# A change to a kernel

A Trainium2 kernel in raw Bass. Each change is traced through the code before it is run; then its result is given, and at the end why.

## The inputs

From the reference program:

~~~python
D_MODEL = 1024
BATCH = 1
SEQ = 128
DEPTH = 1
DEC_BATCH = 1
DEC_SEQ = 256
PAST_LEN = 128
GRID_W = 64
EPS = 1e-6
N_MOD = 6
A_HEADS = 8
A_HEAD_DIM = 64
A_V_DIM = 2 * A_HEAD_DIM
A_QK_W = A_HEADS * 2 * A_HEAD_DIM
A_V_W = A_HEADS * A_V_DIM
Q_BLOCK = 128
ROPE_BASE = 10000.0
S_INNER = 2 * D_MODEL
S_HEADDIM = 64
S_HEADS = S_INNER // S_HEADDIM
S_GROUPS = 4
S_HPG = S_HEADS // S_GROUPS
S_STATE = 128
S_CONV = 3
S_CHUNK = 128
S_CONV_CH = S_INNER + 2 * S_GROUPS * S_STATE
N_EXPERTS = 16
EC_FACTOR = 2
D_FF = 2 * D_MODEL
IN_SIZES = (A_QK_W, A_QK_W, A_V_W, S_INNER, S_CONV_CH, 2 * S_HEADS, 2 * D_MODEL)
IN_SPLIT = tuple(sum(IN_SIZES[:i + 1]) for i in range(len(IN_SIZES) - 1))
IN_WIDTH = sum(IN_SIZES)
kernel_name = 'hybrid_diffattn_ssd_ec_diffusion_step'
~~~

The reference program's inputs, by name, type and shape:

~~~text
x_prompt: float32 [1, 128, 1024]
x_sample: float32 [1, 256, 1024]
cache_k: float32 [1, 1, 128, 8, 128]
cache_v: float32 [1, 1, 128, 8, 128]
state_ssd: float32 [1, 1, 2, 32, 64, 128]
c: float32 [1, 1024]
c_ctx: float32 [1024]
w_ada: float32 [1, 1024, 6144]
b_ada: float32 [1, 6144]
g_pre_mix: float32 [1, 1024]
g_post_mix: float32 [1, 1024]
g_pre_ffn: float32 [1, 1024]
g_post_ffn: float32 [1, 1024]
w_in: float32 [1, 1024, 10304]
lam_q1: float32 [1, 64]
lam_k1: float32 [1, 64]
lam_q2: float32 [1, 64]
lam_k2: float32 [1, 64]
w_subln: float32 [1, 128]
conv_w: float32 [1, 3, 3072]
conv_b: float32 [1, 3072]
dt_bias: float32 [1, 2, 32]
a_log: float32 [1, 2, 32]
d_skip: float32 [1, 32]
w_ssd_norm: float32 [1, 2048]
w_o_attn: float32 [1, 1024, 1024]
w_o_ssd: float32 [1, 2048, 1024]
w_out: float32 [1, 1024, 1024]
w_router: float32 [1, 1024, 16]
w_gate: float32 [1, 16, 1024, 2048]
w_up: float32 [1, 16, 1024, 2048]
w_down: float32 [1, 16, 2048, 1024]
~~~

## The kernel

This version passes the check below. Parts that the changes do not touch are left out, as marked.

~~~python
import math
from contextlib import ExitStack
import numpy as np
import concourse.bass as bass
from concourse import mybir
F32 = mybir.dt.float32
U32 = mybir.dt.uint32
ALU = mybir.AluOpType
ACT = mybir.ActivationFunctionType
AX = mybir.AxisListType
P = 128
NT = 3
NTOK = NT * P
D = 1024
KT = D // P
EPS = 1e-6
CW = 512
A_HEADS, A_HD, A_VD = 8, 64, 128
S_INNER, S_HEADS, S_HD, S_GROUPS, S_STATE = 2048, 32, 64, 4, 128
# ... lines 20 to 30 left out
FF_SLOTS = 6
C_ID, C_ON, C_TF, C_TB, C_COS, C_SIN, C_IO, C_END = 0, 128, 256, 384, 512, 768, 1024, 1026
HEAD_ORDER = np.arange(P).reshape(2, 2, 2, A_HD // 4).transpose(0, 2, 1, 3).reshape(P)
ADA_ORDER = (0, 2, 1, 3, 4, 5, 6, 7, 8, 9, 10, 11)
V_A, V_B, V_DT, V_AL, V_DS, V_END = 0, 96, 209, 273, 337, 369
def mixer_chunks():
    todo = [(("ada", n), "w_ada", ADA_ORDER[n] * CW, 0, slot) for n, slot in enumerate("abde")]
    ring = [(("x", 4), "w_in", B0, 0), (("x", 5), "w_in", C0, 0)]
# ... lines 39 to 46 stand in the diff
        return ("ada", n), "w_ada", ADA_ORDER[n] * CW, 0, slot
    todo += [w_in("v", 0, 2), w_in("v", 1, 3), w_in("q", 0, 0), w_in("k", 0, 1), w_in("ga", 0, 2), ada(4), ada(5)]
    todo += [w_in("q", 1, 0), ada(6), w_in("k", 1, 1), ada(7), w_in("ga", 1, 2), ada(8), ada(9)]
    todo += [(("o_attn", 0), "w_o_attn", 0, 0, 0), ada(10)]
    todo += [(("out", 0), "w_out", 0, 0, 2), (("o_attn", 1), "w_o_attn", CW, 0, 3), (("out", 1), "w_out", CW, 0, 1)]
    todo += [ada(11, "c")]
    return todo
MIXER_CHUNKS = mixer_chunks()
# ... lines 55 to 73 left out
def lay_out_weights(inputs):
# ... lines 75 to 82 left out
    for e in range(NE):
        for c in range(EC):
# ... lines 85 to 93 left out
            elif c < 8:
                block = (gate, up)[u % 2][e][:, u // 2 * D + q * CW:u // 2 * D + (q + 1) * CW]
            elif not e:
# ... lines 97 to 108 left out
    half, nf = A_HD // 2, A_HD // 4
# ... lines 110 to 121 left out
class Count:
    def __init__(self, eng, sem):
        self.eng, self.sem, self.n = eng, sem, 0
    def do(self, ins):
        self.n += 1
        return ins.then_inc(self.sem, 1)
    def settle(self):
        self.eng.wait_ge(self.sem, self.n)
def build(nc, t_in, t_out, consts, scratch):
    ctx = ExitStack()
    with ctx:
        arena = ctx.enter_context(nc.sbuf_tensor("arena", [P, 53184], F32))
        psum = ctx.enter_context(nc.psum_tensor("psum", [P, 8, 512], F32))
        sems = {}
        def sem(name):
            if name not in sems:
                sems[name] = ctx.enter_context(nc.semaphore(name))
            return sems[name]
        def at(kib, *shape):
            n = int(np.prod(shape))
            off = int(kib * 256)
            assert off + n <= 53184, (kib, shape)
            v = arena[:, off:off + n]
            if len(shape) == 1:
                return v
            names = "abcd"[:len(shape)]
            return v.rearrange(f"p ({' '.join(names)}) -> p {' '.join(names)}",
                               **{k: s for k, s in zip(names[1:], shape[1:])})
        slots = [at(16 * s, KT, CW) for s in range(FF_SLOTS)]
# ... lines 151 to 171 left out
        free_after_ssd = sm[0]
# ... lines 173 to 179 left out
        mergedT = at(122, KT, NTOK)
        x_cm = at(32, KT, NTOK)
        rdiag = at(44, NT, P)
        cond_t = at(45.5, 32)
        x_sq = at(46, KT, NTOK)
        x_sum = at(60, NTOK)
        raw2 = at(32, 2, PAD + 2)
# ... lines 187 to 203 stand in the diff
        csT = at(152.25, 2, NT, P)
# ... lines 205 to 210 stand in the diff
        oTa = at(178, A_HEADS, NTOK)
        gaT = at(190, KT, NTOK)
        rope_raw = at(64, 2, 2 * P)
        rope_tmp = at(66, 2 * P)
        rope_partner = at(67, 2, 2 * P)
        prob = at(71, 2, 2, NTOK)
        amix = at(77, 2, NTOK)
# ... lines 218 to 220 left out
        proj_tmp = at(86, 2, NTOK)
# ... lines 222 to 224 left out
        wr, wr_scaled = at(free_after_ssd, KT, NE), at(free_after_ssd + 0.5, 2, KT, NE)
        wr_shift, wr_bias = at(free_after_ssd + 1.5, 2, KT, NE), at(free_after_ssd + 2.5, 2, NE)
        l_bias = at(free_after_ssd + 2.625, 2, NE)
        lg, affin = at(free_after_ssd + 2.75, NT, NE), at(free_after_ssd + 3, NT, NE)
        l_max, l_sum = at(free_after_ssd + 3.25, 4), at(free_after_ssd + 3.375, 4)
        affT = at(free_after_ssd + 3.5, NTOK)
# ... lines 231 to 257 left out
        weight_slot = {0: slots[0], 1: slots[1], 2: slots[2], 3: slots[3], "a": slots[4], "b": at(134, KT, CW),
# ... lines 259 to 262 left out
        chunk_no = {c[0]: n for n, c in enumerate(MIXER_CHUNKS)}
        chunk_slot = [c[4] for c in MIXER_CHUNKS]
        slot_load = [chunk_slot[:n].count(s_) for n, s_ in enumerate(chunk_slot)]
        last_in_slot = [max([m for m in range(n) if chunk_slot[m] == s_], default=None) for n, s_ in enumerate(chunk_slot)]
        AT = {}
        units = [(g, t) for g in range(S_GROUPS) for t in range(NT)]
# ... lines 269 to 274 left out
        NA = len(pairs)
# ... lines 276 to 311 left out
        def _(pe):
            n_p, n_x, n_f, n_t = [0], [0], [0], [0]
            x_ring = [4, 4, 0]
            AT["chunk_end"] = {}
            def p_written():
                pe.wait_ge(sem("p_free"), n_p[0])
            def x_written():
                pe.wait_ge(sem("x_free"), n_x[0])
            def p_bank(k=1):
                n = n_p[0]
                n_p[0] += k
                if n + k > 4:
                    pe.wait_ge(sem("p_free"), n + k - 4)
                return psum[:, n % 4] if k == 1 else None
            def p_done(mm):
                mm.then_inc(sem("p_ready"), 1)
# ... lines 328 to 332 left out
                    pe.wait_ge(sem("x_free"), n - size + 1)
# ... lines 334 to 337 left out
            def x_done(mm):
                mm.then_inc(sem("x_ready"), 1)
            def chunk(*key):
                n = chunk_no[key]
                slot = chunk_slot[n]
                pe.wait_ge(sem(f"w_in_slot{slot}"), 16 * (slot_load[n] + 1))
                return weight_slot[slot]
            def chunk_used(key, signal="p_ready", value=None):
                AT["chunk_end"][chunk_no[key]] = (signal, n_p[0] if value is None else value)
# ... lines 347 to 412 left out
            def first_tile(ct, half):
                w = weight_slot[0]
                if not half:
                    pe.wait_ge(sem("p_free"), first_n + ct - 3)
# ... lines 417 to 424 left out
            pe.wait_ge(sem("w_in_slot0"), 16)
# ... lines 426 to 453 left out
            pe.wait_ge(sem("p_free"), dt_at)
# ... lines 455 to 501 left out
            def back_to_cm(u):
                pe.wait_ge(sem("yn_ready"), u + 1)
                transposes([y1[:, u % 2, c * P:(c + 1) * P] for c in range(4)])
                cm_at.append(n_x[0])
            cm_at = []
            for u, (g, t) in enumerate(units):
# ... lines 508 to 513 left out
                if u + 1 < len(units):
                    inner_products(u + 1)
                side(second)
                if t == 0:
                    for d in range(2):
                        pe.wait_ge(sem("xdec_ready"), 4 * g + d + 1)
                        pe.wait_ge(sem("x_free"), btm_at)
                        b = x_bank()
                        mm = pe.matmul(b[:, :], BTM[:, 0, g * P:(g + 1) * P], xdec[:, d, :], start=True, stop=True)
                        x_done(mm)
                        AT.setdefault("st", []).append(n_x[0])
                if t == 1:
                    for d in range(2):
                        pe.wait_ge(sem("xdec_ready"), 4 * g + 2 + d + 1)
                        b = x_bank()
                        mm = pe.matmul(b[:, :], BTM[:, 1 + d, g * P:(g + 1) * P], xdec[:, d, :],
                                       start=True, stop=True)
                        x_done(mm)
                    hT1_at = n_x[0]
                for item in others:
                    side(item)
                if u:
                    back_to_cm(u - 1)
                pe.wait_ge(sem("m_ready"), u + 1)
                b = x_bank()
                AT.setdefault("y", []).append(n_x[0])
                for h in range(S_HPG):
                    o = b[:, h * S_HD:(h + 1) * S_HD]
                    xh = xTM[:, t, h * S_HD:(h + 1) * S_HD]
                    mm = pe.matmul(o, mbuf[:, u % 2, h, :], xh, start=True, stop=True)
                x_done(mm)
                if t:
                    if t == 1:
                        pe.wait_ge(sem("x_free"), hT1_at)
                        for d in range(2):
                            pe.wait_ge(sem(f"h0_in_d{d}_{g % 2}"), 16 * (g // 2 + 1))
                    for d in range(2):
                        fresh = (t == 1) == (d == 0)
                        b = x_bank()
                        mm = pe.matmul(b[:, :], BC[:, 4 + g, TOK[t]:TOK[t] + P],
# ... lines 554 to 581 stand in the diff
                    pe.wait_ge(sem("f_free"), n_f[0])
                n_f[0] += 1
                b = psum[:, 4]
                if kind == "ada":
                    ada(n, b).then_inc(sem("f_ready"), 1)
                    chunk_used((kind, n), "f_ready", n_f[0])
                    ada_at.append(("f_free", n_f[0]))
                else:
                    key = (kind, n // 4)
                    w = chunk(*key)
# ... lines 592 to 595 left out
                    if n % 4 == 3:
                        chunk_used(key, "f_ready", n_f[0])
                if kind in ("q", "k"):
                    ropes.append(n_f[0])
                    AT["qk_last"] = n_f[0]
            ropes = []
            x_ring_is(5, 3)
# ... lines 603 to 608 stand in the diff
                    fill(("q", "k")[t], 0)
            AT["v"] = n_p[0]
            assert n_p[0] % 2 == 0
            AT["attn"] = n_p[0]
            pe.wait_ge(sem("p_free"), AT["v"])
            pe.wait_ge(sem("rope_done"), 2)
            aT_at, o_at = [], []
            def key_blocks(t):
                return [(0, 0)] if t == 0 else [(b_, b_ + 1) for b_ in range(3)]
            def scores(i):
                h, t = pairs[i]
                k0, kn = (0, P) if t == 0 else (P, NTOK)
                n = n_p[0]
                AT.setdefault("scores", []).append(n)
                if t == 1:
                    pe.wait_ge(sem("rope_done"), 2 * h + 2)
                p_bank(2)
                for m in range(2):
                    r = slice(m * A_HD, (m + 1) * A_HD)
                    mm = pe.matmul(psum[:, (n + m) % 4, 0:kn], qT[r, h, t * P:(t + 1) * P],
                                   kT[r, h, k0:k0 + kn], start=True, stop=True)
                    p_done(mm)
            def out_of_attn(ct, ks):
                w = chunk("o_attn", ct // 4)
                for k in ks:
                    mm = pe.matmul(psum[:, o_bank[ct], 0:NTOK], w[:, k, ct % 4 * P:(ct % 4 + 1) * P], oTa[:, k, :],
# ... lines 635 to 640 left out
            for i in range(NA + 2):
# ... lines 642 to 645 left out
                if 1 <= i <= NA:
# ... lines 647 to 649 left out
                    aT_at.append(n_x[0])
                if i in middle:
                    fill(*middle[i])
                if i == NA:
                    AT["attn_end"] = n_p[0]
                if i >= NA:
                    ct = i - NA
                    n = n_p[0]
                    p_bank()
                    o_bank[ct] = n % 4
                    pe.wait_ge(sem("x_free"), o_at[NA - 4])
                    out_of_attn(ct, range(KT - 1))
                if 1 <= i <= NA:
                    h, t = pairs[i - 1]
                    pe.wait_ge(sem("x_free"), aT_at[i - 1])
# ... lines 665 to 701 left out
            pe.wait_ge(sem("merged_ready"), 2 * KT)
# ... lines 703 to 711 left out
                        pe.wait_ge(sem("x_free"), x2_at[t, k // 4])
# ... lines 713 to 787 left out
            pe.wait_ge(sem("p_free"), n_p[0] - 1)
            first_half_at = n_x[0]
            pe.wait_ge(sem("x_free"), first_half_at)
# ... lines 791 to 825 left out
            def combine(g, half):
# ... lines 827 to 832 left out
                for n, t in enumerate(TILES):
                    bank = combine_banks(g)[half][n]
# ... lines 835 to 840 left out
            def first_expert():
# ... lines 842 to 848 left out
                for c in range(EC):
# ... lines 850 to 865 left out
                    if c < 8:
                        j, up = c // 2, c % 2
                        bank, src, k0 = 2 * up + j % 2, x_in, 0
                        if not up:
                            pe.wait_ge(sem("h_done"), j + 1)
                    else:
                        j, up = (c - 8) // 2, c % 2
                        bank, src, k0 = 5 + j, hT, KT * up
# ... lines 874 to 970 left out
            def into_last_hidden(up):
                e = NE - 1
                w = unit(6 * e + 3 + up)
                for k in range(KT):
# ... lines 975 to 978 left out
                    for q in range(2):
                        mm = pe.matmul(psum[HALF * q:HALF * (q + 1), hidden_banks(e, 1)[up], :], xe[:, k, :],
# ... lines 981 to 1019 left out
        def _(sp):
            sp.dma_start(x_cm.rearrange("p k n -> p (k n)"), t_in["x_cm"]).then_inc(sem("x_in"), 16)
            sp.dma_start(vecs, t_in["vectors"]).then_inc(sem("vec_in"), 16)
            def used(*key):
                name, value = AT["chunk_end"][chunk_no[key]]
                sp.wait_ge(sem(name), value)
            def load_first(half, name):
                sp.dma_start(slots[0][:, 4 * half:4 * half + 4].rearrange("p k n -> p (k n)"),
                             mixer_w[chunk_no["x", 4], :, 4 * half * CW:4 * (half + 1) * CW]).then_inc(sem(name), 16)
            for n in range(NM - 1):
                slot, m = chunk_slot[n], last_in_slot[n]
                if n == chunk_no["ada", 2]:
                    load_first(0, "w_in_slot0")
# ... lines 1033 to 1040 stand in the diff
                sp.dma_start(weight_slot[slot].rearrange("p k n -> p (k n)"), mixer_w[n]).then_inc(sem(f"w_in_slot{slot}"), 16)
                if n == chunk_no["x", 5]:
                    sp.dma_start(lam_in.rearrange("p a d -> p (a d)"), t_in["lam"]).then_inc(sem("lam_in"), 16)
                    sp.dma_start(dt_w.rearrange("p k n -> p (k n)"), dt_cols).then_inc(sem("dtw_in"), 16)
                    sp.dma_start(cst[:, C_TF:C_END], consts[:, C_TF:C_END]).then_inc(sem("const_rest"), 16)
            def load(n, s):
                sp.dma_start(slots[s].rearrange("p k n -> p (k n)"), expert_w[n // EC, n % EC // 2, :, n % 2])\
                  .then_inc(sem(f"ff_slot{s}"), 16)
            def load_early(c, dst, k0, n=None):
                n_ = dst.shape[1]
                n = c if n is None else n
                sp.dma_start(dst.rearrange("p k n -> p (k n)"), expert_w[n // EC, n % EC // 2, :, n % 2, k0 * CW:(k0 + n_) * CW])\
                  .then_inc(sem(f"ff_early{c}"), 16)
            def chunk_used_up(c):
                if c >= 8 and c % 2:
                    sp.wait_ge(sem(f"d_ready{(c - 8) // 2}"), 1)
                elif c % 2:
                    sp.wait_ge(sem("gu_ready"), c // 2 + 1)
                else:
                    sp.wait_ge(sem("ff_used"), c // 2 + 1)
            def unit_used_up(m):
                e, u = divmod(m, 6)
                if e == NE - 1 and u == 2:
                    sp.wait_ge(sem("down_half"), e)
                elif u < 4:
                    sp.wait_ge(sem("up_ready" if u % 2 else "gate_ready"), 2 * e - 1 + u // 2)
                else:
                    sp.wait_ge(sem("down_ready" if u == 5 else "down_half"), e)
            used("o_attn", 0)
            load(1, 0)
            sp.wait_ge(sem("x_ready"), AT["aT_last"])
# ... lines 1072 to 1074 left out
            sp.wait_ge(sem("attn_over"), 1)
            load(6, 5)
            sp.dma_start(early_7.rearrange("p k n -> p (k n)"), mixer_w[NM - 1]).then_inc(sem("w_in_slotc"), 16)
# ... lines 1078 to 1083 left out
            sp.wait_ge(sem("xnew_ready"), 6)
# ... lines 1085 to 1089 left out
            sp.wait_ge(sem("x_free"), AT["routed"])
# ... lines 1091 to 1106 left out
            for m in range(FIRST_PAIR, 6 * NE):
                p, _ = pair_place(m)
                unit_used_up(m - 3)
                if m < 6 * NE - 3:
                    sp.dma_start(slot_pairs[p], expert_w[m // 6, m % 6]).then_inc(sem(f"ff_pair{p}"), 16)
# ... lines 1112 to 1122 left out
            for n, t in enumerate(TILES[:2]):
                sp.wait_ge(sem("out_ready"), n + 1)
                sp.dma_start(t_out["xs"][0, (t - 1) * P:t * P, :], x[:, t, :]).then_inc(sem("x_stored"), 16)
            for h in range(2):
                sp.wait_ge(sem("out_ready"), NT + h)
                sp.dma_start(t_out["xp"][0][:, h * CW:(h + 1) * CW], x[:, 0, h * CW:(h + 1) * CW]).then_inc(sem("x_stored"), 16)
            sp.wait_ge(sem("x_stored"), 16 * (NT + 1))
        n_store = [0]
        @block.gpsimd
        def _(pool):
            pool.memset(stat[:, 40:43], -0.5).then_inc(sem("pool_const"), 1)
            pool.wait_ge(sem("pool_const"), 1)
            def power(out, src, waits):
                pool.wait_ge(sem(waits[0]), waits[1])
                pool.tensor_tensor(out, src, stat[:, 40:41], ALU.pow).then_inc(sem("pow_done"), 1)
            def store(dst, src, waits):
                pool.wait_ge(sem(waits[0]), waits[1])
                n_store[0] += 1
                pool.dma_start(dst, src).then_inc(sem("stored"), 16)
            pool.wait_ge(sem("ms_ready"), 1)
            pool.tensor_tensor(stat[:, 0:3], stat[:, 4:7], stat[:, 40:43], ALU.pow).then_inc(sem("rstd_ready"), 1)
            pool.wait_ge(sem("x_free"), AT["csT"])
            pool.dma_start(scratch.rearrange("d t h l -> h d t l"), csT[0:32]).then_inc(sem("csT_out"), 16)
            pool.wait_ge(sem("csT_out"), 16)
            def load_cs(n):
                g, t = units[n // 2]
# ... lines 1149 to 1153 left out
            def load_h0(g):
                for d in range(2):
                    pool.dma_start(h0T[:, g % 2, d, :], t_in["h0_cm"][d, g]).then_inc(sem(f"h0_in_d{d}_{g % 2}"), 16)
# ... lines 1157 to 1161 left out
            def product(u):
                pool.wait_ge(sem("w_ready"), u + 1)
                pool.wait_ge(sem("e_ready"), u + 1)
                if u >= 2:
                    pool.wait_ge(sem("x_ready"), AT["y"][u - 2])
                pool.tensor_tensor(mbuf[:, u % 2], ebuf[:, 2 * (u % 2)], ebuf[:, 2 * (u % 2) + 1], ALU.mult)\
                    .then_inc(sem("m_ready"), 1)
                if u + 2 < len(units):
# ... lines 1170 to 1172 left out
            for u, (g, t) in enumerate(units):
                if u:
                    y_power(u - 1)
                if t == 0:
                    if g + 1 < S_GROUPS:
                        load_h0(g + 1)
                    for d in range(2):
                        store(t_out["state"][d, g], st_out[:, d], ("x_free", AT["st"][2 * g + d]))
# ... lines 1181 to 1186 stand in the diff
            store(t_out["v"][0, 0].rearrange("s h d -> s (h d)"), vT[:, 0, :], ("p_free", AT["v"]))
            for i in range(NA - 5):
                power(stat[:, 12 + i % 4:13 + i % 4], stat[:, 16 + i % 4:17 + i % 4], ("oms_ready", i + 1))
            for p0 in range(0, P, 16):
                d0 = int(HEAD_ORDER[p0])
                store(t_out["k"][d0:d0 + 16], kT[p0:p0 + 16, :, 0:P], ("f_free", AT["qk_last"]))
            for i in range(NA - 5, NA):
                power(stat[:, 12 + i % 4:13 + i % 4], stat[:, 16 + i % 4:17 + i % 4], ("oms_ready", i + 1))
            pool.wait_ge(sem("p_ready"), AT["scores"][-1])
# ... lines 1196 to 1201 left out
            pool.wait_ge(sem("x_ready"), AT["routed"])
# ... lines 1203 to 1211 left out
        def _(act):
            n_p, n_t, n_c = [0], [0], [0]
            use_of_conv = []
            def p_take():
                n = n_p[0]
                n_p[0] += 1
                act.wait_ge(sem("p_ready"), n + 1)
                return psum[:, n % 4]
            def p_free(ins):
                return ins.then_inc(sem("p_free"), 1)
# ... lines 1222 to 1227 left out
            act.activation(cond_t[:, 0:16], vec_a[:, 80:96], ACT.Tanh, scale=0.5).then_inc(sem("cond_t"), 1)
# ... lines 1229 to 1231 left out
            def ada(j):
                b = p_take()
                if j >= 2:
                    act.wait_ge(sem("x_ready"), AT["ada_x"][j - 2])
                p_free(act.activation(mod_rows[:, j % 2, :], b[:, :], ACT.Copy))
# ... lines 1237 to 1243 left out
            def conv_in(i, ch):
# ... lines 1245 to 1250 left out
                act.wait_ge(sem("p_free"), n_p[0])
# ... lines 1252 to 1262 left out
            def z_tanh(g, t, n):
                act.wait_ge(sem("p_free"), n)
                t_write()
                act.activation(th, zs2[:, g % 2, t, :], ACT.Tanh).then_inc(sem("t_ready"), 1)
# ... lines 1267 to 1288 left out
            for q in range(2):
                rows = slice(64 * q, 64 * q + 64)
                b = p_take()
                p_free(act.activation(dtT[rows], b[rows, 0:NTOK], ACT.Copy))
# ... lines 1293 to 1304 left out
            def distances(u):
                g, t = units[u]
                for d in range(2):
                    n = 2 * u + d
                    act.wait_ge(sem(f"cs_in{n % 4}"), 16 * (n // 4 + 1))
                    for h in range(S_HPG):
                        e_ = ebuf[:, n % 4, h, :]
                        last = act.activation(e_, e_, ACT.Identity, scale=-1.0,
                                              bias=cs[:, t, 32 * d + 8 * g + h:32 * d + 8 * g + h + 1])
                    last.then_inc(sem("d_ready"), 1)
            def decays(u):
                g, t = units[u]
                act.wait_ge(sem("far_ready"), u + 1)
                e_ = ebuf[:, 2 * (u % 2)].rearrange("p h l -> p (h l)")
                act.activation(e_, e_, ACT.Exp, scale=-1.0).then_inc(sem("e_ready"), 1)
                act.wait_ge(sem("x_free"), AT["cb"][u])
                for h in range(S_HPG):
                    last = act.activation(ebuf[:, 2 * (u % 2) + 1, h, :], cbm[:, u % 2, 0, :], ACT.Copy,
                                          scale=dt[:, t, 8 * g + h:8 * g + h + 1])
# ... lines 1324 to 1326 left out
            decays(0)
            items([("z", 0, 2)])
            distances(1)
            for u, (g, t) in enumerate(units):
                if u + 1 < len(units):
                    decays(u + 1)
                items(beside(g, t))
                if u + 2 < len(units):
# ... lines 1335 to 1347 stand in the diff
                act.wait_ge(sem("f_ready"), n_f[0])
                b = psum[:, 4]
                if kind in ("q", "k"):
                    i = n_rope[0]
                    n_rope[0] += 1
                    if i >= 2:
                        act.wait_ge(sem("rope_done"), i - 1)
                    act.activation((qT if kind == "q" else kT)[:, n, 0:P], b[:, 0:P], ACT.Copy)
                    act.activation(rope_raw[:, i % 2, :], b[:, P:NTOK], ACT.Copy).then_inc(sem("f_free"), 1)
                    act.wait_ge(sem("f_free"), n_f[0])
                    for p0 in range(0, P, 32):
                        p1 = p0 ^ 32
                        last = act.activation(rope_partner[p0:p0 + 32, i % 2, :], rope_raw[p1:p1 + 32, i % 2, :], ACT.Copy)
                    last.then_inc(sem("partner_ready"), 1)
                    return
                elif kind == "ga":
                    last = act.activation(gaT[:, n, :], b[:, 0:NTOK], ACT.Tanh, scale=0.5)
                else:
                    act.wait_ge(sem("x_ready"), AT["ada_x"][n - 2])
                    last = act.activation(mod_rows[:, n % 2, :], b[:, :], ACT.Copy)
                last.then_inc(sem("f_free"), 1)
            act.wait_ge(sem("merged_ready"), KT)
            for j in range(2):
                for t in range(NT):
                    b = p_take()
                    vb = 0 if t == 0 else t + 1
                    p_free(act.activation(vT[:, vb, j * CW:(j + 1) * CW], b[:, :], ACT.Copy))
                    if j and t < 2:
                        filled(("q", "k")[t], 0)
            def exps(i):
# ... lines 1378 to 1381 left out
                for m in range(2):
                    b = p_take()
                    p_free(act.activation(prob[:, i % 2, m, 0:kn], b[:, 0:kn], ACT.Exp, scale=A_HD ** -0.5,
# ... lines 1385 to 1393 left out
            for i in range(KT):
                b = p_take()
                if i >= 2:
                    act.wait_ge(sem("merged_ready"), KT + i - 1)
                p_free(act.activation(proj_tmp[:, i % 2, :], b[:, 0:NTOK], ACT.Copy, scale=0.5))
            def y_square(t, j):
                if t != TILES[0]:
                    act.wait_ge(sem("p_free"), n_p[0] - 1)
                b = p_take()
# ... lines 1403 to 1413 left out
            act.wait_ge(sem("x_free"), AT["oTa"])
# ... lines 1415 to 1440 left out
            def diagonals(n):
# ... lines 1442 to 1444 left out
                for q in range(4):
                    act.activation(diag[:, n % 2, q, :], ident, ACT.Copy,
                                   scale=gpost[:, KT + 4 * j + q, cnd:cnd + 1]).then_inc(sem("diag2_ready"), 1)
# ... lines 1448 to 1454 left out
            for j in range(4):
                act.wait_ge(sem("gu_ready"), j + 1)
                act.wait_ge(sem("h_done"), j + 1)
                act.activation(sg[:, j % 2, :], psum[:, j % 2, 0:2 * P], ACT.Silu).then_inc(sem("sg_ready"), 1)
# ... lines 1459 to 1462 left out
            for e in range(1, NE):
# ... lines 1464 to 1466 left out
                for u in range(2):
# ... lines 1468 to 1470 left out
                    act.activation(sg_wide, psum[:, hidden_banks(e, u)[0], :], ACT.Silu).then_inc(sem("sg_wide_ready"), 1)
# ... lines 1472 to 1487 left out
        def _(dve):
            c = Count(dve, sem("dve_step"))
            n_x, n_t, n_c = [0], [0], [0]
            x_ring = [4, 4, 0]
            z_at = {}
            def x_take():
                n = n_x[0]
                n_x[0] += 1
                dve.wait_ge(sem("x_ready"), n + 1)
# ... lines 1497 to 1499 left out
                return ins.then_inc(sem("x_free"), 1)
            def link(ins):
                c.do(ins)
                c.settle()
            def x_settle():
                dve.wait_ge(sem("x_free"), n_x[0])
# ... lines 1506 to 1566 left out
            dve.wait_ge(sem("x_ready"), n_x[0])
# ... lines 1568 to 1636 left out
            dve.wait_ge(sem("x_ready"), n_x[0])
            dve.tensor_tensor(tmp_a, t_tot, cs, ALU.subtract).then_inc(sem("cs_ready"), 1)
# ... lines 1639 to 1689 left out
            for u, (g, t) in enumerate(units):
                hd = slice(S_HPG * g, S_HPG * (g + 1))
                if t == 0:
                    for tt in range(NT):
                        b = x_take()
                        x_free(dve.tensor_copy(xTM[:, tt, :], b[:, :]))
# ... lines 1696 to 1698 left out
                if t == 1:
                    masked(u + 1)
                    for d in range(2):
# ... lines 1702 to 1704 left out
                        link(dve.tensor_tensor(hT1[:, d].rearrange("p (h e) -> p h e", e=S_HD),
                                               h0T[:, g % 2, d].rearrange("p (h e) -> p h e", e=S_HD),
                                               wide(e_tot[:, tt, 32 * d + 8 * g:32 * d + 8 * g + 8], S_HD), ALU.mult))
                        x_free(dve.tensor_tensor(hT1[:, d], hT1[:, d], b[:, :], ALU.add))
                if u + 1 < len(units):
# ... lines 1710 to 1712 left out
                if t != 1 and u + 1 < len(units):
# ... lines 1714 to 1716 left out
                if u + 1 < len(units):
                    weights(u + 1)
                if t == 0:
                    for d in range(2):
# ... lines 1721 to 1723 left out
                        x_free(dve.tensor_copy(st_out[:, d, :], b[:, :]))
# ... lines 1725 to 1729 left out
                yv = y1[:, u % 2, :]
                yh = yv.rearrange("p (h e) -> p h e", e=S_HD)
                link(dve.tensor_tensor(yh, xTM[:, t].rearrange("p (h e) -> p h e", e=S_HD), wide(d_skip[:, hd], S_HD), ALU.mult))
# ... lines 1733 to 1735 left out
                if t:
                    for d in range(2):
                        b = x_take()
                        x_free(dve.tensor_tensor(ytmp.rearrange("p (h e) -> p h e", e=S_HD),
# ... lines 1740 to 1742 left out
                        link(dve.tensor_tensor(yv, yv, ytmp, ALU.add))
                dve.wait_ge(sem("t_used"), z_at[g, t])
                dve.tensor_tensor(yv, yv, zs2[:, g % 2, t, :], ALU.mult).then_inc(sem("y_ready"), 1)
            mean_square(len(units) - 1)
            rstd_of(len(units) - 1)
            o_out(len(units) - 1)
            dve.wait_ge(sem("stored"), 32 * S_GROUPS)
# ... lines 1750 to 1759 stand in the diff
                i = n_rope[0]
                n_rope[0] += 1
                dst = qT[:, h, P:NTOK] if kind == "q" else kT[:, h, 2 * P:4 * P]
                dve.wait_ge(sem("partner_ready"), i + 1)
                c.do(dve.tensor_tensor(dst, rope_raw[:, i % 2, :], cos_t, ALU.mult))
                c.do(dve.tensor_tensor(rope_tmp, rope_partner[:, i % 2, :], sin_t, ALU.mult))
                c.settle()
                dve.tensor_tensor(dst, dst, rope_tmp, ALU.add).then_inc(sem("rope_done"), 1)
# ... lines 1768 to 1770 left out
            def row_maxima(i):
                n = AT["scores"][i]
                dve.wait_ge(sem("p_ready"), n + 2)
                b0 = n % 4
                link(dve.tensor_reduce(row_max[:, i % 2, :], psum[:, b0:b0 + 2, 0:keys(i)], AX.X, ALU.max))
                dve.tensor_scalar(neg_max[:, i % 2, :], row_max[:, i % 2, :], -(A_HD ** -0.5), None, ALU.mult)\
                   .then_inc(sem("nmax_ready"), 1)
            def mix(j):
                n = keys(j)
                dve.wait_ge(sem("p_free"), AT["scores"][j] + 2)
                link(dve.reciprocal(inv_sum[:, j % 2, :], row_sum[:, j % 2, :]))
                c.do(dve.tensor_tensor(inv_sum[:, j % 2, 1:2], inv_sum[:, j % 2, 1:2], lam_t[:, 4:5], ALU.mult))
                link(dve.tensor_scalar(amix[:, j % 2, 0:n], prob[:, j % 2, 0, 0:n], inv_sum[:, j % 2, 0:1], None, ALU.mult))
# ... lines 1784 to 1788 left out
            for i in range(NA + 2):
# ... lines 1790 to 1797 left out
                if 1 <= i <= NA:
# ... lines 1799 to 1804 left out
                    dve.tensor_tensor_reduce(out=o_junk, in0=o_sb[:, j % 4, :], in1=o_sb[:, j % 4, :],
                                             scale=1.0 / A_VD, scalar=EPS, op0=ALU.mult, op1=ALU.add,
# ... lines 1807 to 1835 left out
            def merge(i):
                dve.wait_ge(sem("p_free"), AT["attn_end"] + i + 1)
                tv = proj_tmp[:, i % 2, :]
                link(dve.scalar_tensor_tensor(tv, gaT[:, i, :], 1.0, tv, ALU.add, ALU.mult))
                dve.tensor_tensor(mergedT[:, i, :], mergedT[:, i, :], tv, ALU.add).then_inc(sem("merged_ready"), 1)
# ... lines 1841 to 1853 left out
            dve.wait_ge(sem("merged_ready"), 2 * KT)
# ... lines 1855 to 1857 left out
            def gated(t, j):
                n = 2 * TILES.index(t) + j
                at_ = AT["w_out"][n]
                dve.wait_ge(sem("p_free"), at_)
# ... lines 1862 to 1864 left out
            def y_mean(t):
                m = TILES.index(t)
                dve.wait_ge(sem("p_free"), AT["w_out"][2 * m + 1])
# ... lines 1868 to 1883 left out
            def logits(t):
# ... lines 1885 to 1889 left out
                dve.tensor_scalar(lg[:, t, :], lg[:, t, :], l_max[:, t:t + 1], None, ALU.subtract).then_inc(sem("lgm_ready"), 1)
# ... lines 1891 to 2007 left out
            def combined(g, half):
                for n, t in enumerate(TILES):
                    dve.wait_ge(sem("comb_ready"), 6 * g + 3 * half + n + 1)
                    acc = y[:, t, half * CW:(half + 1) * CW]
                    bank = psum[:, combine_banks(g)[half][n], :]
                    if g == 0:
                        dve.tensor_copy(acc, bank).then_inc(sem("comb_done"), 1)
                    else:
                        dve.tensor_tensor(acc, acc, bank, ALU.add).then_inc(sem("comb_done"), 1)
            def first_hidden_to_cm(j):
                dve.wait_ge(sem("hT_psum"), j + 1)
                dve.tensor_copy(hT[:, 4 * j:4 * j + 4, :].rearrange("p (q a) s -> p a q s", a=2),
                                psum[:, 4, 0:2 * P].rearrange("p (a q s) -> p a q s", a=2, q=2)).then_inc(sem("hT_done"), 1)
# ... lines 2021 to 2118 left out
~~~

## The check

Each version is built for the chip and then run in the instruction-level simulator with its race detector on. The run must end, and the outputs must be finite and agree with the reference within bounds. A version can fail by a data race, a semaphore race, a deadlock, NaN or inf, wrong values, a read of memory that it has not written, or a refusal by the build. The simulator fills memory that was never written with NaN and refuses most reads of bytes that still belong to an earlier tile.

## Change 1, to the kernel above

~~~diff
--- before.py
+++ after.py
@@ -39,8 +39,10 @@
     for g in range(S_GROUPS):
         ring += [(("x", g), "w_in", X0 + g * CW, 0), (("z", g), "w_in", Z0 + g * CW, 0)]
     ring += [(("g", j), "w_in", GS0 + j * CW, 0) for j in range(2)]
-    ring += [(("o_ssd", 2 * j + k), "w_o_ssd", j * CW, k) for j in range(2) for k in range(2)]
+    ring += [(("o_ssd", k), "w_o_ssd", 0, k) for k in range(2)]
     todo += [(*c, n % 2) for n, c in enumerate(ring)]
+    todo.insert(len(todo) - 1, (("o_ssd", 2), "w_o_ssd", CW, 0, 2))
+    todo.append((("o_ssd", 3), "w_o_ssd", CW, 1, "b"))
     def w_in(kind, j, slot):
         return (kind, j), "w_in", {"q": Q0, "k": K0, "v": V0, "ga": GA0}[kind] + j * CW, 0, slot
     def ada(n, slot=3):
@@ -187,17 +189,17 @@
         conv2 = at(35.25, 2, PAD)
         th = at(38.5, 512)
         xs = at(40.5, 4, PAD)
-        xTM = at(46.75, NT, 512)
+        xTM = at(48, NT, 512)
         dtT = at(46.75, NTOK)
-        zs2 = at(52.75, 2, NT, 512)
-        h0T = at(64.75, 2, 2, 512)
-        hT1 = at(72.75, 2, 512)
-        xdec = at(76.75, 2, 512)
-        y1 = at(80.75, 2, 512)
-        ytmp = at(84.75, 512)
-        junk = at(86.75, 512)
-        cbm = at(88.75, 2, 2, P)
-        st_out = at(90.75, 2, 512)
+        zs2 = at(54.0, 2, NT, 512)
+        h0T = at(66.0, 2, 2, 512)
+        hT1 = at(74.0, 2, 512)
+        xdec = at(78.0, 2, 512)
+        y1 = at(82.0, 2, 512)
+        ytmp = at(86.0, 512)
+        junk = at(88.0, 512)
+        cbm = at(90.0, 2, 2, P)
+        st_out = at(92.0, 2, 512)
         BC = at(134, 8, PAD)
         BTM = at(146.25, NT, 512)
         oT = at(152.25, 16, NTOK)
@@ -205,6 +207,13 @@
         mbuf = at(122, 2, S_HPG, P)
         ebuf = at(176.25, 4, S_HPG, P)
         gsT = at(192.25, KT, NTOK)
+        HT = NTOK // 2
+        t1 = at(54, KT, HT)
+        t2 = at(82, KT, HT)
+        v1, v5 = at(204.5, 4, HT), at(88, 4, HT)
+        proj4, c22 = at(free_after_ssd, 4, HT), at(91, 2, HT)
+        b11, b12 = oT[:, 0:KT, 0:HT], oT[:, 0:KT, HT:NTOK]
+        b21, b22 = oT[:, KT:16, 0:HT], oT[:, KT:16, HT:NTOK]
         qT = at(134, A_HEADS, NTOK)
         kT = at(146, A_HEADS, 512)
         vT = at(162, 4, D)
@@ -554,28 +563,56 @@
                                        h0T[:, g % 2, d, :] if fresh else hT1[:, d, :], start=True, stop=True)
                         x_done(mm)
             AT["gs"] = n_p[0]
+            AT["y_over"] = n_x[0]
+            gs = AT["gs"]
+            f0 = gs % 4
+            def part(bank, ct, w, b):
+                for k in range(KT):
+                    mm = pe.matmul(psum[:, bank, 0:HT], w[:, k, ct * P:(ct + 1) * P], b[:, k, :],
+                                   start=k == 0, stop=k == KT - 1)
+                return mm
             pe.wait_ge(sem("x_free"), cm_at[5])
-            for j in range(2):
-                n0 = n_p[0]
-                p_bank(4)
-                for k2 in range(2):
-                    if j == 0 and k2 == 1:
-                        back_to_cm(len(units) - 1)
-                        x_written()
-                    key = ("o_ssd", 2 * j + k2)
-                    w = chunk(*key)
-                    for ct in range(4):
-                        for k in range(KT):
-                            mm = pe.matmul(psum[:, (n0 + ct) % 4, 0:NTOK], w[:, k, ct * P:(ct + 1) * P],
-                                           oT[:, k2 * KT + k, :], start=k2 == 0 and k == 0,
-                                           stop=k2 == 1 and k == KT - 1)
-                        if k2 == 1:
-                            p_done(mm)
-                    if k2 == 1:
-                        chunk_used(key)
-                    else:
-                        mm.then_inc(sem("half_used"), 1)
-                        chunk_used(key, "half_used", j + 1)
+            p_bank(4)
+            w = chunk("o_ssd", 0)
+            for ct in range(4):
+                p_done(part((f0 + ct) % 4, ct, w, b11))
+                if ct == 2:
+                    back_to_cm(len(units) - 1)
+            w = chunk("o_ssd", 1)
+            pe.wait_ge(sem("x_free"), cm_at[10])
+            for ct in range(4):
+                pe.wait_ge(sem("p_free"), gs + ct + 1)
+                p_done(part((f0 + ct) % 4, ct, w, b21))
+            x_written()
+            pe.wait_ge(sem("pool_sum"), 3)
+            for ct in range(4):
+                pe.wait_ge(sem("p_free"), gs + 4 + ct + 1)
+                p_done(part((f0 + ct) % 4, ct, weight_slot[2], t1))
+            n_p[0] = gs + 12
+            AT["s1_used"] = n_p[0]
+            chunk_used(("o_ssd", 2))
+            pe.wait_ge(sem("vector_sum"), 3)
+            for ct in range(4):
+                pe.wait_ge(sem("p_free"), gs + 8 + ct + 1)
+                mm = part((f0 + ct) % 4, ct, weight_slot[0], b12)
+            mm.then_inc(sem("product_done"), 1)
+            chunk_used(("o_ssd", 0), "product_done", 2)
+            pe.wait_ge(sem("vector_sum"), 5)
+            for ct in range(4):
+                part(4 + ct, ct, slots[4], t2).then_inc(sem("product_done"), 1)
+            w = chunk("o_ssd", 3)
+            pe.wait_ge(sem("vector_sum"), 6)
+            for ct in range(4):
+                pe.wait_ge(sem("product_read"), ct + 1)
+                mm = part((f0 + ct) % 4, ct, w, b21)
+                mm.then_inc(sem("product_done"), 1)
+            chunk_used(("o_ssd", 3), "product_done", 9)
+            pe.wait_ge(sem("vector_sum"), 7)
+            for ct in range(4):
+                mm = part(4 + ct, ct, weight_slot[1], b22)
+                mm.then_inc(sem("product_done"), 1)
+            chunk_used(("o_ssd", 1), "product_done", 13)
+            pe.wait_ge(sem("product_read"), 8)
             fills = []
             def fill(kind, n):
                 if n_f[0]:
@@ -603,6 +640,7 @@
             AT["v0"] = n_p[0]
             for t in range(NT):
                 tm_tile(("v", 0), t)
+            pe.wait_ge(sem("product_read"), 12)
             for t in range(NT):
                 tm_tile(("v", 1), t)
                 if t < 2:
@@ -1033,8 +1071,13 @@
                 if n == chunk_no["x", 4]:
                     load_first(1, "w_in_rest")
                     continue
-                if slot in (2, 3) and m is None:
-                    sp.wait_ge(sem("ssd_over"), 1)
+                if n == chunk_no["o_ssd", 2]:
+                    sp.wait_ge(sem("y_ready"), 10)
+                elif n == chunk_no["o_ssd", 3]:
+                    sp.wait_ge(sem("x_ready"), AT["y_over"])
+                elif n == chunk_no["v", 1]:
+                    sp.wait_ge(sem("p_ready"), AT["s1_used"])
+                    sp.wait_ge(sem("vector_sum"), 4)
                 if m is not None:
                     name, value = AT["chunk_end"][m]
                     sp.wait_ge(sem(name), value)
@@ -1181,6 +1224,15 @@
                 if u + 1 < len(units):
                     product(u + 1)
             y_power(len(units) - 1)
+            pool.wait_ge(sem("y_ready"), len(units))
+            pool.tensor_tensor(t1, b12, b11, ALU.subtract).then_inc(sem("pool_sum"), 1)
+            n_b = slot_load[chunk_no["o_ssd", 3]] + 1
+            pool.wait_ge(sem("w_in_slotb"), 16 * n_b)
+            for half in range(2):
+                ks = slice(4 * half, 4 * half + 4)
+                pool.wait_ge(sem("vector_sum"), half + 1)
+                pool.tensor_tensor(weight_slot[2][:, ks], weight_slot[2][:, ks], weight_slot["b"][:, ks], ALU.add)\
+                    .then_inc(sem("pool_sum"), 1)
             pool.wait_ge(sem("p_ready"), AT["v0"] + 1)
             pool.dma_start(kT[:, :, P:2 * P], t_in["ck_cm"]).then_inc(sem("ck_in"), 16)
             pool.dma_start(vT[:, 1, :], t_in["cache_v"][0, 0].rearrange("s h d -> s (h d)")).then_inc(sem("cv_in"), 16)
@@ -1335,13 +1387,12 @@
                     distances(u + 2)
                 act.wait_ge(sem("y_ready"), u + 1)
                 act.activation(junk, y1[:, u % 2, :], ACT.Square, accum_out=stat[:, 36 + u % 2:37 + u % 2]).then_inc(sem("ysq_ready"), 1)
-            for i in range(KT):
-                b = p_take()
-                if i >= 2:
-                    act.wait_ge(sem("merged_ready"), i - 1)
-                else:
+            for dst in (v1, proj4, v5):
+                if dst is v5:
                     act.wait_ge(sem("ssd_over"), 1)
-                p_free(act.activation(proj_tmp[:, i % 2, :], b[:, 0:NTOK], ACT.Copy, scale=0.5))
+                for ct in range(4):
+                    b = p_take()
+                    p_free(act.activation(dst[:, ct], b[:, 0:HT], ACT.Copy, scale=0.5))
             n_f, n_rope = [0], [0]
             def filled(kind, n):
                 n_f[0] += 1
@@ -1750,10 +1801,52 @@
             dve.wait_ge(sem("p_free"), AT["gs"])
             x_settle()
             dve.memset(lam_t[:, 6:7], 0.0).then_inc(sem("ssd_over"), 1)
-            for i in range(KT):
-                dve.wait_ge(sem("p_free"), AT["gs"] + i + 1)
-                dve.scalar_tensor_tensor(mergedT[:, i, :], gsT[:, i, :], 1.0, proj_tmp[:, i % 2, :],
-                                         ALU.add, ALU.mult).then_inc(sem("merged_ready"), 1)
+            def merge(i, lo, src):
+                return dve.scalar_tensor_tensor(mergedT[:, i, lo:lo + HT], gsT[:, i, lo:lo + HT], 1.0, src, ALU.add, ALU.mult)
+            gs = AT["gs"]
+            dve.wait_ge(sem("w_in_slot2"), 16)
+            dve.wait_ge(sem("p_ready"), gs + 4)
+            for half in range(2):
+                ks = slice(4 * half, 4 * half + 4)
+                dve.tensor_tensor(weight_slot[0][:, ks], weight_slot[0][:, ks], weight_slot[2][:, ks], ALU.subtract)\
+                   .then_inc(sem("vector_sum"), 1)
+            dve.wait_ge(sem("pool_sum"), 1)
+            dve.tensor_tensor(b12, b22, b12, ALU.subtract).then_inc(sem("vector_sum"), 1)
+            dve.tensor_tensor(t2, b22, t1, ALU.subtract).then_inc(sem("vector_sum"), 1)
+            dve.wait_ge(sem("vector_sum"), 2)
+            dve.wait_ge(sem("w_in_slotb"), 16 * (slot_load[chunk_no["o_ssd", 3]] + 1))
+            dve.tensor_tensor(slots[4], weight_slot["b"], weight_slot[0], ALU.subtract).then_inc(sem("vector_sum"), 1)
+            for i in range(4):
+                dve.wait_ge(sem("p_free"), gs + 4 + i + 1)
+                link(dve.tensor_tensor(proj4[:, i], proj4[:, i], v1[:, i], ALU.add))
+                merge(i, 0, proj4[:, i])
+            dve.wait_ge(sem("p_ready"), gs + 8)
+            dve.wait_ge(sem("vector_sum"), 4)
+            dve.tensor_tensor(b21, b21, t2, ALU.subtract).then_inc(sem("vector_sum"), 1)
+            dve.wait_ge(sem("vector_sum"), 5)
+            dve.tensor_tensor(weight_slot[1], weight_slot[1], slots[4], ALU.subtract).then_inc(sem("vector_sum"), 1)
+            dve.wait_ge(sem("p_free"), gs + 12)
+            for i in range(4):
+                dve.wait_ge(sem("product_done"), 1 + i + 1)
+                link(dve.scalar_tensor_tensor(v1[:, i], psum[:, 4 + i, 0:HT], 0.5, v1[:, i], ALU.mult, ALU.add))
+                dve.scalar_tensor_tensor(proj4[:, i], psum[:, (gs + i) % 4, 0:HT], 0.5, v1[:, i], ALU.mult, ALU.add)\
+                   .then_inc(sem("product_read"), 1)
+                dve.wait_ge(sem("product_read"), i + 1)
+                link(dve.tensor_tensor(c22[:, i % 2], proj4[:, i], v5[:, i], ALU.add))
+                c.do(dve.tensor_tensor(v5[:, i], v5[:, i], v1[:, i], ALU.add))
+                merge(4 + i, HT, c22[:, i % 2])
+            for i in range(4):
+                dve.wait_ge(sem("product_done"), 5 + i + 1)
+                dve.scalar_tensor_tensor(proj4[:, i], psum[:, (gs + i) % 4, 0:HT], 0.5, proj4[:, i], ALU.mult, ALU.add)\
+                   .then_inc(sem("product_read"), 1)
+                dve.wait_ge(sem("product_read"), 4 + i + 1)
+                merge(4 + i, 0, proj4[:, i]).then_inc(sem("merged_ready"), 1)
+            c.settle()
+            for i in range(4):
+                dve.wait_ge(sem("product_done"), 9 + i + 1)
+                dve.scalar_tensor_tensor(v5[:, i], psum[:, 4 + i, 0:HT], 0.5, v5[:, i], ALU.mult, ALU.add).then_inc(sem("product_read"), 1)
+                dve.wait_ge(sem("product_read"), 8 + i + 1)
+                merge(i, HT, v5[:, i]).then_inc(sem("merged_ready"), 1)
             x_ring[:] = 5, 3, n_x[0]
             n_rope = [0]
             def rope(kind, h):
~~~

### Trace

1. Hunks in order.
   - `mixer_chunks`: `o_ssd` 0 and 1 stay in the ring (slots 0, 1). Chunk 2 goes to slot 2, inserted before chunk 1. Chunk 3 goes to slot "b".
   - Layout: `xTM` moves to 48 KiB and `zs2`…`st_out` move up by 1.25. New views are `t1`, `t2`, `v1`, `v5`, `proj4`, `c22` and the four quarters of `oT`.
   - PE: seven half-width products in banks `(f0+ct)%4` and `4+ct`, with `product_done`, `product_read`, `vector_sum`, `pool_sum`. A wait for 12 precedes `("v", 1)`.
   - SP: new gates for `o_ssd` 2, `o_ssd` 3 and `v` 1.
   - Pool: `t1` and the slot 2 sum.
   - ACT: 12 evacuations.
   - DVE: sums, combinations, merges.

2. Algebra. Let A11 = chunk 0, A12 = chunk 1, A21 = chunk 2, A22 = chunk 3.
   - Slot 0 becomes S3 = A11−A21 and slot 2 becomes S1 = A21+A22.
   - `slots[4]` = A22−S3 = S2 and slot 1 = A12−S2 = S4.
   - `t1` = b12−b11, `b12` becomes b22−b12 = T3, `t2` = b22−t1, and `b21` becomes b21−t2 = −T4.
   - The products are P1, P2, P5 = S1·T1, P7 = S3·T3, P6 = S2·T2, −P4 and P3 = S4·b22.
   - Merges: P1+P2 to (i, 0); P1+P6+P7+P5 to (4+i, HT); P1+P6+P7−P4 to (4+i, 0); P1+P6+P5+P3 to (i, HT).
   - That is Winograd's form with every sign right. Each product gets 0.5 once, from ACT `scale=0.5` or the DVE scalar 0.5.

3. Are products read from overwritten sources? P1 reads slot 0 and b11; DVE changes slot 0 only after `p_ready` gs+4. P2 reads slot 1 and b21; both change after `p_ready` gs+8. `b12` is overwritten after `pool_sum` 1, when `t1` has read it. Slot 2 halves are rewritten by Pool after `vector_sum` 1 and 2, when DVE has read them. b11 and b22 are never rewritten.

4. `vector_sum` in program order: 1, 2 slot 0 halves; 3 `b12`; 4 `t2`; 5 `slots[4]`; 6 `b21`; 7 slot 1. PE waits 3 for P7, 5 for P6, 6 for −P4 and 7 for P3, which match. DVE waits on itself at 2 (before S2), 4 (before `b21`) and 5 (before slot 1), so its read-after-write pairs have the semaphore that the Trainium skill's VectorE page demands.

5. `product_done`: P7's last matmul gives 1, P6 gives 2..5, −P4 gives 6..9, P3 gives 10..13. DVE loop 1 waits 2+i: at i=0 that is P7 and P6 bank 4; at i=3 it is 5. Loop 2 waits 6+i and loop 3 waits 10+i. TensorE's page says matmuls complete in program order, so one increment on P7's last matmul covers all four banks.

6. PSUM reuse.
   - P2, P5 and P7 wait `p_free` gs+ct+1, gs+4+ct+1 and gs+8+ct+1: ACT has emptied that bank.
   - P6 goes to banks 4..7, the x ring; `x_written()` after P2 has waited for every x read, unit 11 included.
   - −P4 waits `product_read` ct+1, after P7 is read.
   - P3 into 4..7 has no wait of its own on reads. Does it need one? The −P4 loop ended at `product_read` 4, and DVE's read of bank 7 sits before that increment. Closed.
   - `v` 0 waits 8, so −P4 has been read. `fill` in bank 4 comes after the wait for 12. No VectorE instruction takes two PSUM inputs.

7. Counts. ACT takes 12 banks and PE sets `n_p[0] = gs + 12`; these agree, and 12 versus the former 8 keeps n mod 4. `merged_ready` gets 4+4 = 8 = KT, so `wait_ge(sem("merged_ready"), KT)` and later `KT + i - 1` still hold. The eighth increment follows `product_done` 13, so ACT writes `vT`, `qT`, `gaT`, `rope_raw` only when `oT`, slot "b", `gsT` and `slots[4]` are finished with.

8. Operands ready? P1 waits `x_free` cm_at[5], units 0..5, channel blocks 0..7. P2 covers tokens 0..191, units 6, 7, 9, 10, and waits cm_at[10]. Pool's `t1` needs units 0..5 in `oT`, written by DVE before the twelfth `y_ready`. b22 needs unit 11: DVE has `x_settle()`.

9. Memory, in KiB.
   - `t1` 54–60 lies on `zs2`, last read before `y_ready` 12.
   - `t2` 82–88 lies on `y1` and `ytmp`; the unit 11 transposes and ACT's square precede `x_settle`.
   - `slots[4]` 64–80 lies on `zs2`, `h0T`, `hT1`, `xdec`, whose PE reads are over.
   - `v5` 88–91 waits `ssd_over`. `c22` 91–92.5 touches `st_out`, covered by the wait for 128 on `stored`.
   - `proj4` is written before `ssd_over`. Can SSD tables still be live? PE waited `yn_ready` 12 inside P1, so the unit arithmetic is finished; only the copy-out remains, in left-out lines.
   - `v1` ends at 207.5; the arena is 53184·4 = 212736 bytes, 207.75 KiB. What else may lie at 204.5 is left out; `gsT` ends at 204.25.
   - `st_out` now ends at 96, formerly 94.75; any neighbour there is left out.

10. Loads.
    - `o_ssd` 2 overwrites 32–48: `raw2`, `conv2`, `th`, `xs`, and `dtT`'s first part. `y_ready` 10 means unit (3, 0) is done; `xs` was transposed into `xTM` before it. `th` for group 3's z tiles is the open point, as `beside` is left out. The order seen, `("z", 0, 2)` before the loop, puts a group's z ahead of its first unit.
    - `o_ssd` 3 at 134–150 covers `BC` and part of `BTM`; `x_ready` y_over follows the last y matmul. Slot "b" held `ada` 1 before, so its count is 32, as Pool and DVE wait.
    - `v` 1 in slot 3 (48–64) waits P5 (gs+12) and `vector_sum` 4, the two readers of `t1`.
    - `v` 0 in slot 2 waits gs+12. `q` 0 waits `product_done` 2, after `vector_sum` 5, so S3 has been read by both engines. `k` 0 waits 13.
    - The cache DMA into `kT` waits `p_ready` v0+1, after P3 on PE.

11. Can the waits form a ring? SP's gate at `y_ready` 10 delays `o_ssd` 1, which no unit needs. PE's P1 needs `yn_ready` 12, fed by DVE, ACT and `y_power`, all issued before Pool's new waits. Pool's sum needs chunk 3 and `vector_sum` 1 and 2, which need P1 and chunk 2. `vector_sum` 5 needs no later PE work. `vector_sum` 6 needs ACT's `proj4`, hence P2. ACT's `v5` needs `ssd_over`, issued earlier on DVE. No ring.

12. DVE neighbours. `v1`'s update is linked before `proj4` reads it; `proj4` is waited by `product_read`; `c22` is linked; `v5` is settled by the next `link` or by `c.settle()` before loop 3. Reuse of `c22[:, i % 2]` is write-after-read on DVE, covered by the `link` waits of the next iteration, which come after the `merge` that reads it and before the rewrite. The local `merge` is redefined only after these calls.

13. Weighing. No printed line leads to a failure. The riskiest new access is the early load of `o_ssd` 2 over the convolution buffers and `th`; `sp.wait_ge(sem("y_ready"), 10)` closes it as far as printed code shows. Next come the unseen neighbours of `v1` and `st_out`. The forecast is a pass, with a race as the likeliest miss.

Verdict before the run: it passes the check (chance of passing: 80 in 100).

### Result

The version passed the check.

## Why change 1 passed

A near version failed with a data race:

~~~text
RaceCondition: Single-core race (core 0)
WRITE(arena) without proper synchronization with prior op READ(arena) which is DVE instruction #485, but this WRITE is only synchronized with DVE instructions through #484. The current op is SDMA packets on HWDGE queue of SP (qSPDynamicHW) engines 0,1,2,3,4,5,6,7,8,9,10,11,12,13,14,15 (#28 on engine 0).
Prior Instruction I-7300 : DVE TensorTensor wait:S[w_in_slotb]>=32 out=[dt.float32@arena_set+16384:[[53184, 128], [1, 4096]]] in=[dt.float32@arena_set+34304:[[53184, 128], [1, 4096]], dt.float32@arena_set:[[53184, 128], [1, 4096]]] op=AluOpType.subtract  update:S[vector_sum]++1
[cut]
~~~

From that version to this one:

~~~diff
--- before.py
+++ after.py
@@ -597,5 +597,5 @@
                 mm = part((f0 + ct) % 4, ct, weight_slot[0], b12)
             mm.then_inc(sem("product_done"), 1)
-            chunk_used(("o_ssd", 0), "product_done", 1)
+            chunk_used(("o_ssd", 0), "product_done", 2)
             pe.wait_ge(sem("vector_sum"), 5)
             for ct in range(4):
~~~

The easiest place to break was the reload of slot 0. After `o_ssd` 0, slot 0 holds S3, which has two readers: the P7 matmuls on PE and `dve.tensor_tensor(slots[4], weight_slot["b"], weight_slot[0], ALU.subtract)` on DVE. The next slot 0 load, `("q", 0)`, has as its own wait only the value set by `chunk_used(("o_ssd", 0), "product_done", 2)`, through `sp.wait_ge(sem(name), value)`.

The P7 matmuls bring `product_done` to 1, behind `vector_sum` 3. The second increment is P6's first, and PE issues it after `pe.wait_ge(sem("vector_sum"), 5)`. The DVE subtract makes that fifth increment, so 2 orders the load after both readers.

With 1, the near version's only differing value, the load follows P7 and, through the earlier gate of `v` 1 on the same SP queue, `vector_sum` 4, but nothing orders it after the fifth increment. The message fits: the read is DVE #485, with output at element 16384 (64 KiB, `slots[4]`) and inputs at 34304 (134 KiB, slot "b") and 0 (slot 0). The write is synchronized with DVE only through #484. It is an SP DMA, likely `("q", 0)`, since its destination is cut.

The deciding rule is the message's: a write must be ordered after the prior read. The increments come from the code.

The trace in hindsight. Step 10 decided it: "`q` 0 waits `product_done` 2, after `vector_sum` 5, so S3 has been read by both engines", which is the ordering the near version lacks. Recounts of steps 4 to 7 and 9 agree: 7 `vector_sum`, 13 `product_done`, 12 `product_read`, 8 `merged_ready`, and 207.5 of 207.75 KiB. Step 13 ranked the `o_ssd` 2 load riskiest instead. That doubt over `th` rested on the left-out `beside`, and the neighbours of `v1` and `st_out` also on left-out lines; the pass settles all three for the simulator, not for the chip. The count of 32 for slot "b" is confirmed by `w_in_slotb]>=32` in the message.

To carry over. When a weight slot gains a second reader on another engine, check that the count releasing the slot for its next load comes after every reader, not just after the matmul that used it.
